# A change to a kernel

A Trainium2 kernel in raw Bass. Each change is traced through the code before it is run; then its result is given, and at the end why.

## The inputs

From the reference program:

~~~python
D_MODEL = 1024
BATCH = 1
SEQ = 128
DEPTH = 2
DEC_BATCH = 1
DEC_SEQ = 256
PAST_LEN = 128
GRID_W = 64
N_MIXERS = 2
EPS = 1e-6
N_MOD = 9
D_FF = 2816
FFN_RES = 0.5
D_RNN = 1280
RG_BLOCKS = 10
RG_BLOCK = D_RNN // RG_BLOCKS
CONV_W = 4
CONV_PAD_L = (CONV_W - 1) // 2
RG_C = 8.0
GLA_HEADS = 4
GLA_QK = D_MODEL // 2
GLA_V = D_MODEL
GLA_DK = GLA_QK // GLA_HEADS
GLA_DV = GLA_V // GLA_HEADS
GLA_RANK = 16
GLA_TAU = 16.0
GLA_CHUNK = 32
GLA_IN = 2 * GLA_QK + 2 * GLA_V + 2 * GLA_RANK
kernel_name = "hybrid_rglru_gla_diffusion_step"
~~~

The reference program's inputs, by name, type and shape:

~~~text
x_prompt: float32 [1, 128, 1024]
x_sample: float32 [1, 256, 1024]
c: float32 [1, 1024]
state_rglru: float32 [1, 1, 2, 1280]
state_gla: float32 [1, 1, 2, 4, 128, 256]
c_ctx: float32 [1024]
ada_w: float32 [2, 1024, 9216]
ada_b: float32 [2, 9216]
norm_g: float32 [2, 3, 1024]
ffn_w_in: float32 [2, 2, 1024, 5632]
ffn_w_out: float32 [2, 2, 2816, 1024]
rg_w_in: float32 [1, 1024, 2560]
rg_conv_w: float32 [1, 4, 1280]
rg_conv_b: float32 [1, 1280]
rg_w_a: float32 [1, 2, 10, 128, 128]
rg_b_a: float32 [1, 2, 1280]
rg_w_i: float32 [1, 2, 10, 128, 128]
rg_b_i: float32 [1, 2, 1280]
rg_lambda: float32 [1, 2, 1280]
rg_w_out: float32 [1, 1280, 1024]
gla_w_in: float32 [1, 1024, 3104]
gla_w_g2: float32 [1, 2, 16, 512]
gla_b_g: float32 [1, 2, 512]
gla_norm: float32 [1, 1024]
gla_w_out: float32 [1, 1024, 1024]
final_norm: float32 [1024]
~~~

## The kernel

This version passes the check below. Parts that the changes do not touch are left out, as marked.

~~~python
from contextlib import ExitStack
import numpy as np
import concourse.bass as bass
from concourse import mybir
F32 = mybir.dt.float32
F32R = mybir.dt.float32r
U8 = mybir.dt.uint8
ACT = mybir.ActivationFunctionType
ALU = mybir.AluOpType
P = 128
D = 1024
DC = D // P
TP, TS = 128, 256
T = TP + TS
GROUPS = [(0, TP, 0), (TP, TS, 1)]
# ... lines 16 to 21 left out
DR = 1280
RC = DR // P
# ... lines 24 to 50 left out
PHASES = [("ffn_in0", 2 * FC, DC * P), ("ffn_out0", 2 * DC, WMAX), ("rg", len(RG_SEQ), DC * P),
          ("rg_out", DC, RC * P),
# ... lines 53 to 78 left out
for _name, _w in [("c", 2 * DC), ("ada_b", 2 * ADA_PER_LAYER), ("norm_g", 6 * DC), ("final_g", DC),
                  ("conv_w", RC * CW), ("conv_b", RC), ("gate_b", 4 * RC), ("lam", 2 * RC), ("h0", 2 * RC),
                  ("gla_b", 2 * HEADS), ("gla_g", DC), ("wz", DC * 2 * RANK), ("ident", P)]:
# ... lines 82 to 84 left out
def build(nc, d):
# ... lines 86 to 90 left out
    with ctx:
# ... lines 92 to 103 left out
        ones = sb("ones", [P, P])
        eps = sb("eps", [P, 1])
        rgc = sb("rgc", [P, 12, 2 * RC])
        rg_state = sb("rg_state", [P, 2, RC])
# ... lines 108 to 125 left out
        gate = sb("gate", [P, RC, T], F32, rg_scope)
        y32 = sb("y32", [P, RC, T], F32, rg_scope)
# ... lines 128 to 133 left out
        y_hi = sb("y_hi", [P, RC, T], F32R, rgy_scope)
        y_lo = sb("y_lo", [P, RC, T], F32R, rgy_scope)
# ... lines 136 to 162 left out
        s_slot = [rgs[:, j, :, :] for j in range(3, 6)] + [tmp_b[:, :, :]]
# ... lines 164 to 176 left out
        bank = [ctx.enter_context(nc.psum_tensor(f"bank{i}", [P, 512], F32)) for i in range(4)]
# ... lines 178 to 196 left out
        ident = sm("ident")
# ... lines 198 to 213 left out
        w_used = sem("w_used")
# ... lines 215 to 261 left out
        rg_scanned = sem("rg_scanned")
        rg_kept = sem("rg_kept")
# ... lines 264 to 268 left out
        gelu_ready = sem("gelu_ready")
# ... lines 270 to 350 left out
        def _(sp):
# ... lines 352 to 370 left out
            for b in range(RING - 1):
                load_block(d["ffn_in"][0], 0, b)
            first_pair(2)
            sp.dma_start(extra[:, :], d["c_row"].to_broadcast([P, 2 * D])).then_inc(crow_loaded, 16)
            for k in range(3, DC):
                first_pair(k)
            load_block(d["ffn_in"][0], 0, RING - 1)
            phase("ffn_in0", d["ffn_in"][0])
            phase("ffn_out0", d["ffn_out"][0])
            for n, (kind, m) in enumerate(RG_SEQ):
                s, g = n % RING, len(gates_of(m))
                sp.wait_ge(w_split, BASE["rg"] + n - RING + 1)
                if kind == "g":
                    sp.dma_start(raw[:, s, 0:g * 4 * P].rearrange("p (a k) -> p a k", a=g),
                                 d["rg_gates"][m:m + g].rearrange("a p k -> p a k")).then_inc(w_loaded[s], 16)
                else:
                    sp.dma_start(raw[:, s, 0:DC * P], d["rg_in"][2 * m + (kind == "b")]).then_inc(w_loaded[s], 16)
            phase("rg_out", d["rg_out"])
            for f in (1, 2):
                phase(f"ffn_in{f}", d["ffn_in"][f])
                phase(f"ffn_out{f}", d["ffn_out"][f])
            for name in ("gla_qk", "gla_v", "gla_r", "gla_out"):
                phase(name, d[name])
                if name == "gla_qk":
                    sp.wait_ge(ada_used, 2 * ADA_PER_LAYER)
                    sp.dma_start(ada_raw[:, :, :].rearrange("p a b -> p (a b)"), d["s0"]).then_inc(s0_loaded, 16)
            phase("ffn_in3", d["ffn_in"][3])
            phase("ffn_out3", d["ffn_out"][3])
            for m in range(DC):
                sp.wait_ge(h_ready, 8 * 6 + m + 1)
                sp.dma_start(d["y"][:, m, :], y_out[:, m, :]).then_inc(out_done, 16)
            sp.wait_ge(out_done, 16 * DC)
            sp.wait_ge(state_out, 16 * (HEADS + 1))
        @block.gpsimd
        def _(pool):
            seq = Seq(pool, pool_seq)
            pool.memset(ones[:, :], 1.0).then_inc(consts, 1)
            pool.memset(eps[:, :], EPS).then_inc(consts, 1)
            pool.memset(reset[:, :], 1.0).then_inc(consts, 1)
            pool.wait_ge(consts, 3)
            pool.memset(reset[:, :].rearrange("p (n t) -> p n t", t=P)[:, :, 0:1], 0.0).then_inc(consts, 1)
            def ada_run(first, n):
                with pool.Fori(0, n // ADA_RING) as i:
                    for b in range(ADA_RING):
                        pool.wait_ge(ada_used, ADA_RING * i + (first + b - ADA_RING + 1))
                        pool.wait_ge(consts, 1)
                        pool.dma_start(ada_raw[:, b, :],
                                       d["ada_w"][bass.ds(ADA_RING * i + (first + b), 1)].rearrange("a p k -> p (a k)")
                                       ).then_inc(ada_loaded[b], 16)
            def ada_load(n):
                pool.wait_ge(ada_used, n - ADA_RING + 1)
                pool.dma_start(ada_raw[:, n % ADA_RING, :], d["ada_w"][n]).then_inc(ada_loaded[n % ADA_RING], 16)
            def low_y(m):
                pool.wait_ge(rg_yhi, m + 1)
                nc.gpsimd.tensor_tensor(y_lo[:, m, :], y32[:, m, :], y_hi[:, m, :].bitcast(F32),
                                        ALU.subtract).then_inc(rg_yready, 1)
            n_ada = ADA_START
            for f in (0, 1, 2):
                ada_run(n_ada, ADA_IN[f])
                n_ada += ADA_IN[f]
                if f == 0:
                    pool.wait_ge(w_used, BASE["ffn_out0"])
                    pool.dma_start(mask_in, d["masks"]).then_inc(masks_loaded, 16)
                for n in range(n_ada, n_ada + ADA_OUT):
                    ada_load(n)
                n_ada += ADA_OUT
                if f == 0:
                    for m in range(RC):
                        pool.wait_ge(rg_scanned, 2 * m + 2)
                        s = s_slot[m % len(s_slot)]
                        nc.gpsimd.tensor_copy(rg_state[:, 0, m:m + 1], s[:, 0, TP - 1:TP])
                        nc.gpsimd.tensor_copy(rg_state[:, 1, m:m + 1], s[:, 1, 0:1]).then_inc(rg_kept, 1)
                        if m >= 2:
                            low_y(m - 2)
                    for m in (RC - 2, RC - 1):
                        low_y(m)
            for hd in range(HEADS):
                pool.wait_ge(b_ready, 2 * hd + 2)
                for l, s in enumerate(LEVELS):
                    n = hd * NLEV + l
                    if n >= 4:
                        pn = n - 4
                        pool.wait_ge(s_done, pn // NLEV * (NLEV + 1) + pn % NLEV + 2)
                    f, b = (bcum[:, hd, j, :].rearrange("p (n h s) -> p n h s", h=2, s=s) for j in range(2))
                    eq, ek = (e_slot[n % 4][:, j, :].rearrange("p (n h s) -> p n h s", h=2, s=s) for j in range(2))
                    nb = T // (2 * s)
                    ref_f = f[:, :, 0, s - 1:s].to_broadcast([P, nb, s])
                    ref_b = b[:, :, 1, 0:1].to_broadcast([P, nb, s])
                    nc.gpsimd.tensor_tensor(eq[:, :, 1, :], f[:, :, 1, :], ref_f, ALU.subtract)
                    nc.gpsimd.tensor_tensor(eq[:, :, 0, :], b[:, :, 0, :], ref_b, ALU.subtract)
                    nc.gpsimd.tensor_tensor(ek[:, :, 0, :], ref_f, f[:, :, 0, :], ALU.subtract)
                    nc.gpsimd.tensor_tensor(ek[:, :, 1, :], ref_b, b[:, :, 1, :], ALU.subtract).then_inc(d_ready, 1)
        @block.tensor
        def _(pe):
            def tile(out, slot, ks, hi, lo, start, stop, at=0):
                for j, k in enumerate(ks):
                    w = slice((at + j) * P, (at + j + 1) * P)
                    pe.matmul(out, w_hi_sb[:, slot, w], hi[k], start=start and j == 0, stop=False)
                    pe.matmul(out, w_hi_sb[:, slot, w], lo[k], start=False, stop=False)
                    last = pe.matmul(out, w_lo_sb[:, slot, w], hi[k], start=False,
                                     stop=stop and j == len(ks) - 1)
                return last
            h_chunks = ([h_hi[:, k, :] for k in range(DC)], [h_lo[:, k, :] for k in range(DC)])
            a_chunks = ([a_hi[:, k, :] for k in range(FC)], [a_lo[:, k, :] for k in range(FC)])
            y_chunks = ([y_hi[:, k, :] for k in range(RC)], [y_lo[:, k, :] for k in range(RC)])
# ... lines 476 to 481 stand in the diff
                    pe.matmul(sum_ps[:, t:t + 1], ss[:, t * P:(t + 1) * P], ones[:, 0:1], start=t == 0, stop=False)
            def norm_sums(q):
                if q:
                    first_sums(q)
                    keep_busy(2)
                if q == 0:
                    pe.wait_ge(sq_ready, 1)
                    for t in range(NT):
                        pe.matmul(sum_ps[:, t:t + 1], ss[:, t * P:(t + 1) * P], ones[:, 0:1], start=t == 0, stop=False)
                else:
                    pe.wait_ge(sq_sample, q)
                for t in (1, 2, 0):
                    if t == 0:
                        pe.wait_ge(sq_ready, q + 1)
                    last = pe.matmul(sum_ps[:, t:t + 1], sq_last[:, t * P:(t + 1) * P], ones[:, 0:1], start=False,
                                     stop=t == 0)
                last.then_inc(sum_done, 1)
            def spread_factor(q):
                pe.wait_ge(factor_ready, q + 1)
                for t in range(NT):
                    last = pe.matmul(rinv[:, t * P:(t + 1) * P], rstd[:, t:t + 1].to_broadcast([P, P]), ident,
                                     start=True, stop=True)
                last.then_inc(rinv_ready, 1)
            def norm(q):
                norm_sums(q)
                keep_busy(3)
                spread_factor(q)
                if q < 6:
                    keep_busy(6)
            def arriving(base, ks, chunks, hi_ready, ready, n0, early=5, bank=bank, together=RING):
                for b in range(together):
                    pe.wait_ge(w_split, base + b + 1)
                for k in range(early):
                    w = slice(k * P, (k + 1) * P)
                    pe.wait_ge(hi_ready, n0 + k + 1)
                    if k == 0 and hi_ready is hhi_ready:
                        pe.wait_ge(h_prompt, n0 // DC + 1)
                    for b in range(together):
                        pe.matmul(bank[b][:, 0:T], w_hi_sb[:, b, w], chunks[0][k], start=k == 0, stop=False)
                        pe.matmul(bank[b][:, 0:T], w_lo_sb[:, b, w], chunks[0][k], start=False, stop=False)
                    pe.wait_ge(ready, n0 + k + 1)
                    for b in range(together):
                        pe.matmul(bank[b][:, 0:T], w_hi_sb[:, b, w], chunks[1][k], start=False, stop=False)
                pe.wait_ge(ready, n0 + len(ks))
                for b in range(together):
                    tile(bank[b][:, 0:T], b, ks[early:], *chunks, False, True, early).then_inc(w_used, 1)
                for b in range(together, RING):
                    pe.wait_ge(w_split, base + b + 1)
                    tile(bank[b][:, 0:T], b, ks, *chunks, True, True).then_inc(w_used, 1)
            def one_tile_blocks(name, chunks, ks, hi_ready, ready, n0, early=5, together=RING):
                base, n = BASE[name], COUNT[name]
                if base:
                    pe.wait_ge(drained, base)
                    arriving(base, ks, chunks, hi_ready, ready, n0, early, bank, together)
                else:
                    first_tiles(together)
                with pe.Fori(1, n // RING) as i:
                    for b in range(RING):
                        pe.wait_ge(drained, RING * i + (base + b - RING + 1))
                        pe.wait_ge(w_split, RING * i + (base + b + 1))
                        tile(bank[b][:, 0:T], b, ks, *chunks, True, True).then_inc(w_used, 1)
            def mod_row(k):
                n = ADA_BY_PE.index(k)
                pe.wait_ge(ada_first_loaded[k], 16)
                if n >= 2:
# ... lines 547 to 552 left out
            def turn_row(k):
                n = ADA_BY_PE.index(k)
                pe.wait_ge(row_copied, n + 1)
                for c in range(2):
                    last = pe.matmul(mod_bank[n % 2][:, 2 * P + 2 * c:2 * P + 2 * c + 2],
                                     ada_first[0:2, 2 * k, c * P:(c + 1) * P], ident[0:2, 0:2], start=True, stop=True)
                last.then_inc(row_turned, 1)
            def first_tiles(together):
# ... lines 561 to 567 left out
                            pe.wait_ge(w_split, b + 1)
                        pe.matmul(bank[b][:, 0:T], w_hi_sb[:, b, w], h_chunks[0][k], start=k == 0, stop=False)
                        pe.matmul(bank[b][:, 0:T], w_lo_sb[:, b, w], h_chunks[0][k], start=False, stop=False)
                    pe.wait_ge(h_ready, k + 1)
                    for b in range(together):
                        last = pe.matmul(bank[b][:, 0:T], w_hi_sb[:, b, w], h_chunks[1][k], start=False, stop=k == DC - 1)
                        if k == DC - 1:
                            last.then_inc(w_used, 1)
                pe.wait_ge(consts, 1)
                for _ in range(16):
                    pe.matmul(bank[6][:, 0:P], ones[:, :], ones[:, :], start=True, stop=True)
                pe.wait_ge(csil_ready, 1)
                mod_row(0)
                mod_row(1)
                turn_row(0)
                keep_busy(8)
                norm_sums(0)
                turn_row(1)
                spread_factor(0)
                mod_row(2)
                part(0)
                turn_row(2)
                part(1)
                mod_row(4)
                part(2)
                turn_row(4)
                mod_row(6)
                part(3)
                turn_row(6)
                mod_row(7)
                part(4)
                turn_row(7)
                part(5)
                part(6)
                part(7)
                for b in range(together, RING):
                    pe.wait_ge(w_split, b + 1)
                    tile(bank[b][:, 0:T], b, range(DC), *h_chunks, True, True).then_inc(w_used, 1)
            def ffn_out(f):
                base, n = BASE[f"ffn_out{f}"], COUNT[f"ffn_out{f}"]
                with pe.Fori(0, n // RING) as i:
                    for b in range(RING):
                        half, t = b % 2, b // 2
                        if half == 0:
                            pe.wait_ge(drained, RING * i + (base + b - 2))
                        if b == 1:
                            pe.wait_ge(a_ready, FC * (f + 1))
                        pe.wait_ge(w_split, RING * i + (base + b + 1))
                        tile(bank[t][:, 0:T], b, range(KH * half, KH * half + KH), *a_chunks,
                             half == 0, half == 1).then_inc(w_used, 1)
            def ffn(f, q):
                if q:
                    norm(q)
                one_tile_blocks(f"ffn_in{f}", h_chunks, range(DC), hhi_ready, h_ready, DC * q, DC - 1, RING - 1)
                pe.wait_ge(a_ready, FC * f + KH)
                ffn_out(f)
            ffn(0, 0)
            norm(1)
            base = BASE["rg"]
            pe.wait_ge(drained, base)
            arriving(base, range(DC), h_chunks, hhi_ready, h_ready, DC, DC - 1, bank, RING - 1)
            for n, (kind, m) in enumerate(RG_SEQ):
                if n < RING:
                    continue
                pe.wait_ge(w_split, base + n + 1)
                if kind == "g":
# ... lines 634 to 639 stand in the diff
                            if mm and t == 2:
                                pe.wait_ge(rg_p, mm)
                            last = tile(bank[out][:, 0:T], n % RING, [0], [xc_hi[:, mm % 3, :]], [xc_lo[:, mm % 3, :]],
                                        True, True, at + t)
                            if t == 3 and mm == gates_of(m)[-1]:
                                last.then_inc(w_used, 1)
                            else:
                                last.then_inc(gate_done, 1)
                    continue
                if kind == "x":
                    out = X_BANK[m]
                    pe.wait_ge(conv_done, X_AFTER_CONV[m])
                else:
                    out = B_BANK[m]
                    if m in B_AFTER_CONV:
                        pe.wait_ge(conv_done, B_AFTER_CONV[m])
                    else:
# ... lines 657 to 662 stand in the diff
            pe.wait_ge(gelu_ready, RC)
            for b in range(RING, DC):
                pe.wait_ge(w_split, base + b + 1)
                tile(bank[b - RING][:, 0:T], b % RING, range(RC), *y_chunks, True, True).then_inc(w_used, 1)
            ffn(1, 2)
            ffn(2, 3)
            norm(4)
            base = BASE["gla_qk"]
            pe.wait_ge(drained, base)
            arriving(base, range(DC), h_chunks, hhi_ready, h_ready, DC * 4, DC - 1, bank, RING - 1)
            for k in range(DC):
                w = slice(2 * RANK * k, 2 * RANK * k + P)
                pe.matmul(bank[4][:, 0:T], wz_hi[:, w], h_hi[:, k, :], start=k == 0, stop=False)
                pe.matmul(bank[4][:, 0:T], wz_hi[:, w], h_lo[:, k, :], start=False, stop=False)
                last = pe.matmul(bank[4][:, 0:T], wz_lo[:, w], h_hi[:, k, :], start=False, stop=k == DC - 1)
            last.then_inc(z_done, 1)
            for b in range(RING, DC):
                pe.wait_ge(drained, base + b - RING + 1)
                pe.wait_ge(w_split, base + b + 1)
                tile(bank[b % RING][:, 0:T], b % RING, range(DC), *h_chunks, True, True).then_inc(w_used, 1)
                if b == RING:
                    pe.wait_ge(z_copied, 1)
                    pe.wait_ge(wg2_loaded, 16)
                for u in ZZ_AT[b - RING]:
                    hd, dr = u // 2, u % 2
                    if u >= 4:
                        pe.wait_ge(zz_drained, u - 3)
                    pe.matmul(bank[4 + u % 4][:, 0:T], wg2[:, dr, hd * P:(hd + 1) * P], zT, start=True,
                              stop=True).then_inc(zz_done, 1)
            def value_part(b, t):
                base = BASE["gla_v"]
                if t == 0:
                    pe.wait_ge(w_split, base + b + 1)
                    if b == 0:
                        pe.wait_ge(drained, base)
                s = b % RING
                tok = slice(t * P, (t + 1) * P)
                if b == 0 and t == NT - 1:
                    pe.wait_ge(zz_drained, 2 * HEADS)
                for half in range(2):
                    out = bank[V_BANKS[2 * t + half]][:, :]
                    c = slice(512 * half, 512 * half + 512)
                    pe.matmul(out, h_hi[:, b, tok], w_hi_sb[:, s, c], start=b == 0, stop=False)
                    pe.matmul(out, h_hi[:, b, tok], w_lo_sb[:, s, c], start=False, stop=False)
                    last = pe.matmul(out, h_lo[:, b, tok], w_hi_sb[:, s, c], start=False, stop=b == DC - 1)
                if t == NT - 1:
                    last.then_inc(w_used, 1)
            def r_part(b, half):
                if half == 0:
                    if b < 2:
                        pe.wait_ge(v_copied, b + 1)
                    else:
                        pe.wait_ge(r_copied, b - 1)
                    pe.wait_ge(w_split, BASE["gla_r"] + b + 1)
                ks = range(DC // 2 * half, DC // 2 * half + DC // 2)
                last = tile(bank[b % 2][:, 0:T], b % RING, ks, *h_chunks, half == 0, half == 1, ks[0])
                if half:
                    last.then_inc(w_used, 1)
            def level(n):
                hd, l = divmod(n, NLEV + 1)
                if n >= 2:
                    pe.wait_ge(s_drained, n - 1)
                else:
                    pe.wait_ge(zz_drained, 2 * HEADS)
                if l:
# ... lines 728 to 735 left out
            def turn_keys(hd):
# ... lines 737 to 741 left out
                for j in range(4):
                    last = pe.transpose(bank[2][:, j * P:(j + 1) * P], kbar[:, j, :], ident)
# ... lines 744 to 775 left out
            def output_sums(hd, r_blocks):
# ... lines 777 to 779 left out
                for t in range(NT):
                    tok = slice(t * P, (t + 1) * P)
                    out = osum_ps[hd][:, t:t + 1]
                    pe.matmul(out, ss[:, tok], ones[:, 0:1], start=True, stop=False)
                    last = pe.matmul(out, sq[:, tok], ones[:, 0:1], start=False, stop=True)
                last.then_inc(osum_done, 1)
            def spread(hd):
# ... lines 787 to 791 left out
                for t in range(NT):
                    n = hd * NT + t
                    last = pe.matmul(bank[4 + hd][:, t * P:(t + 1) * P], rstd[:, n:n + 1].to_broadcast([P, P]), ident,
# ... lines 795 to 854 left out
        def _(act):
# ... lines 856 to 865 left out
            def ahead(n):
                if n + RING < BLOCKS:
                    hi_of(n + RING)
            def norm_stats(q):
                nc.scalar.preload_act_table_set("sqrt_and_others")
                act.wait_ge(x_sample, q)
                A(sq_last[:, TP:T], x[:, DC - 1, TP:T], ACT.Square).then_inc(sq_sample, 1)
                act.wait_ge(x_ready, DC * q)
                A(sq_last[:, 0:TP], x[:, DC - 1, 0:TP], ACT.Square).then_inc(sq_ready, 1)
# ... lines 875 to 903 left out
            def first_phase():
                act.wait_ge(small_loaded, 16)
                A(csil[:, :, :], csm, ACT.Silu).then_inc(csil_ready, 1)
                nc.scalar.preload_act_table_set("sqrt_and_others")
# ... lines 908 to 920 left out
                nc.scalar.preload_act_table_set("silu_and_others")
# ... lines 922 to 940 left out
            def norm_apply(q, tables):
                nc.scalar.preload_act_table_set(tables)
# ... lines 943 to 1019 left out
            def copy_keys(hd):
# ... lines 1021 to 1024 left out
                for j in range(2):
                    last = A(qfb[:, j, :], bcum[:, hd, j, TP:T], ACT.Exp, scale=1.0 / TAU)
# ... lines 1027 to 1062 left out
            def gates(m):
                n = block_of(m)
                a, s = a_slot[m % 4], s_slot[m % 4]
                col = [slice(dr * RC + m, dr * RC + m + 1) for dr in range(2)]
# ... lines 1067 to 1070 left out
                for dr in range(2):
# ... lines 1072 to 1078 left out
                    if m >= 4:
                        act.wait_ge(rg_yc, m - 3)
                        act.wait_ge(rg_kept, m - 3)
# ... lines 1082 to 1085 left out
            def root(m):
                act.wait_ge(gate_read, 4 * m + 4)
                A(s_slot[m % 4], s_slot[m % 4], ACT.Sqrt, scale=0.25).then_inc(rg_root, 1)
            def gelu(m):
                act.wait_ge(w_used, base + RG_AT["b", m] + 1)
                A(gate[:, m, :], bank[B_BANK[m]][:, 0:T], ACT.Gelu_apprx_tanh).then_inc(gelu_ready, 1)
# ... lines 1092 to 1109 left out
            nc.scalar.preload_act_table_set("sqrt_and_others")
            root(0)
            ahead(base + 5)
            root(1)
            high_xc(3)
            ahead(base + 6)
            high_xc(4)
            nc.scalar.preload_act_table_set("gelu_apprx_tanh_and_others")
            gelu(0)
            ahead(base + 7)
            centre_tap(5)
            ahead(base + 8)
            nc.scalar.preload_act_table_set("exp_and_others")
            gates(2)
            ahead(base + 9)
            centre_tap(6)
            gates(3)
            nc.scalar.preload_act_table_set("sqrt_and_others")
            root(2)
            ahead(base + 10)
            root(3)
            ahead(base + 11)
            nc.scalar.preload_act_table_set("gelu_apprx_tanh_and_others")
            gelu(1)
            ahead(base + 12)
            high_xc(5)
            gelu(2)
            high_xc(6)
            ahead(base + 13)
            centre_tap(7)
            high_y(0)
            ahead(base + 14)
            ahead(base + 15)
            gelu(3)
            nc.scalar.preload_act_table_set("exp_and_others")
            gates(4)
            ahead(base + 16)
            centre_tap(8)
            ahead(base + 17)
            gates(5)
            nc.scalar.preload_act_table_set("sqrt_and_others")
            root(4)
            root(5)
            high_xc(7)
            high_y(1)
            centre_tap(9)
            ahead(base + 18)
            high_xc(8)
            nc.scalar.preload_act_table_set("gelu_apprx_tanh_and_others")
            gelu(4)
            ahead(base + 19)
            gelu(5)
            ahead(base + 20)
            high_xc(9)
            nc.scalar.preload_act_table_set("exp_and_others")
            gates(6)
            ahead(base + 21)
            ahead(base + 22)
            high_y(2)
            gates(7)
            ahead(base + 23)
            nc.scalar.preload_act_table_set("sqrt_and_others")
            root(6)
            ahead(base + 24)
            ahead(base + 25)
            root(7)
            nc.scalar.preload_act_table_set("exp_and_others")
            gates(8)
            ahead(base + 26)
            gates(9)
            ahead(base + 27)
# ... lines 1181 to 1198 stand in the diff
            act.dma_start(d["rg_state"], rg_state[:, :, :]).then_inc(state_out, 16)
            only_weights("rg_out", 2, 1)
            norm(2, "silu_and_others")
            ffn_in(1)
            only_weights("ffn_out1", 3, 2)
            norm(3, "silu_and_others")
            ffn_in(2)
            only_weights("ffn_out2", 4, 2)
            norm(4, "natural_log_exp_and_others")
            act.dma_start(wg2[:, :, :], d["wg2"]).then_inc(wg2_loaded, 16)
            for b in range(RING):
                ahead(BASE["gla_qk"] + b)
            act.wait_ge(z_done, 1)
            A(zT, bank[4][0:2 * RANK, 0:T], ACT.Copy).then_inc(z_copied, 1)
            for b in range(RING, DC):
                n = BASE["gla_qk"] + b
                act.wait_ge(w_used, n + 1)
                act.wait_ge(drained, n)
                A(qk[:, b // 2, b % 2, :], bank[b % RING][:, 0:T], ACT.Copy,
                  scale=1.0 if b % 2 else QSCALE).then_inc(drained, 1)
                ahead(n)
                for u0 in ZZ_AT[b - RING][::2]:
                    made = seq.value()
                    for u in (u0, u0 + 1):
                        act.wait_ge(zz_done, u + 1)
                        if u >= 4:
                            act.wait_ge(b_ready, u - 3)
                        seq.mark(A(zz_tmp[u % 4], bank[4 + u % 4][:, 0:T], ACT.Abs,
                                   bias=gla_b[:, u % 2, u // 2:u // 2 + 1]))
                    for u in (u0, u0 + 1):
                        act.wait_ge(act_seq, made + 1 + u % 2)
                        seq.mark(A(zz_tmp[u % 4], zz_tmp[u % 4], ACT.Exp, scale=-1.0))
                    for u in (u0, u0 + 1):
                        act.wait_ge(act_seq, made + 3 + u % 2)
                        A(zz_tmp[u % 4], zz_tmp[u % 4], ACT.Ln, bias=1.0).then_inc(sp_ready, 1)
                if b >= DC - 2:
                    level_exp(LEVELS_AT[0][b - DC + 3])
            for s in range(2 * DC):
                if s == DC:
                    nc.scalar.preload_act_table_set("exp_and_others")
                if s - 1 in OUT_AT:
                    copy_outputs(OUT_AT.index(s - 1))
                if s - 1 in TURN_AT:
                    copy_keys(TURN_AT.index(s - 1))
                if s in TURN_AT:
                    key_factors(TURN_AT.index(s))
                for n in LEVELS_AT[s + 1][:2]:
                    level_exp(n)
                if s in STATE_AT:
                    copy_states(STATE_AT.index(s))
                if s == 2 * DC - 1:
                    for m in range(4):
                        high_og(m)
                    nc.scalar.preload_act_table_set("exp_and_others")
                    r_gate(DC - 1)
                    nc.scalar.preload_act_table_set("sqrt_and_others")
                    og_std(HEADS, (HEADS - 1) * NT, HEADS * NT, osum_ps[HEADS - 1])
                    for m in (4, 5):
                        high_og(m)
                    ahead(BASE["gla_v"] + s)
                    break
                ahead(BASE["gla_v"] + s)
                if s == DC - 1:
                    act.wait_ge(w_used, BASE["gla_r"])
                    for j in range(3):
# ... lines 1264 to 1269 left out
                if s == SUM_AT[-1]:
                    nc.scalar.preload_act_table_set("sqrt_and_others")
# ... lines 1272 to 1280 left out
        def _(dve):
# ... lines 1282 to 1290 left out
            def ahead(n):
                if n + RING < BLOCKS:
                    lo_of(n + RING)
# ... lines 1294 to 1352 left out
            def scaled(q, m):
# ... lines 1354 to 1361 left out
                if m == 0:
                    layer, j = layer_of(q)
                    dve.wait_ge(y_ready, DC * q + 1)
                    V.tensor_scalar(h_hi[:, 0, 0:TP], tmp_a[:, 0, 0:TP], mod[:, layer, 3 * j * DC, 0:1], None,
# ... lines 1366 to 1547 left out
            first_phase()
            n_ada = ADA_START
            ffn_in(0, n_ada)
            take_mods(n_ada, n_ada + ADA_IN[0], n_ada + ADA_IN[0])
            n_ada += ADA_IN[0]
            make_halfgate(0)
            make_gain(1)
            rg_constants()
            ffn_out(0, n_ada)
            norm(1, n_ada, ADA_OUT)
            n_ada += ADA_OUT
            base = BASE["rg"]
            taken = Seq(dve, conv_step)
            def taps(m):
                dve.wait_ge(tap_ready, m + 1)
                out, ps = xc[:, m % 4, :], bank[X_BANK[m]][:, 0:T]
                out3, ps3 = (v.rearrange("p (a b) -> p a b", a=NT) for v in (out, ps))
                for k in (0, 2, 3):
                    s = k - 1
                    w = conv_w[:, m, k:k + 1]
                    to, fr = (slice(1, P), slice(0, P - 1)) if s < 0 else (slice(0, P - s), slice(s, P))
                    V.scalar_tensor_tensor(out3[:, :, to], ps3[:, :, fr], w, out3[:, :, to], ALU.mult, ALU.add)
                    to = slice(2 * P, 2 * P + 1) if s < 0 else slice(2 * P - s, 2 * P)
                    fr = slice(2 * P - 1, 2 * P) if s < 0 else slice(2 * P, 2 * P + s)
                    last = V.scalar_tensor_tensor(out[:, to], ps[:, fr], w, out[:, to], ALU.mult, ALU.add)
                    if k < 3:
                        taken.step(last)
                    else:
                        last.then_inc(conv_done, 1)
            def low_xc(m):
                dve.wait_ge(xchi_ready, m + 1)
                V.tensor_tensor(xc_lo[:, m % 3, :], xc[:, m % 4, :], xc_hi[:, m % 3, :].bitcast(F32),
                                ALU.subtract).then_inc(xc_ready, 1)
            def gated(m):
                dve.wait_ge(tanh_i, 2 * m + 2)
                if m >= 3:
                    dve.wait_ge(rg_scanned, 2 * m - 4)
                ti = wide[:, :].rearrange("p (a b) -> p a b", a=2)[:, :, 0:T]
                xs = xc[:, m % 4:m % 4 + 1, :].to_broadcast([P, 2, T])
                V.scalar_tensor_tensor(u_slot[m % 3], ti, 1.0, xs, ALU.add, ALU.mult).then_inc(rg_p, 1)
            def coefficient(m):
                s = s_slot[m % 4]
                dve.wait_ge(rg_root, m + 1)
                V.scalar_tensor_tensor(s, a_slot[m % 4], 1.0, s, ALU.add, ALU.mult).then_inc(rg_q, 1)
            def driven(m):
                u = u_slot[m % 3]
                dve.wait_ge(rg_q, m + 1)
                dve.wait_ge(rg_p, m + 1)
                V.tensor_tensor(u, u, s_slot[m % 4], ALU.mult).then_inc(rg_u, 1)
            def from_state(m):
                u, a = u_slot[m % 3], a_slot[m % 4]
                dve.wait_ge(rg_u, m + 1)
                V.scalar_tensor_tensor(u[:, 0, TP:TP + 1], a[:, 0, TP:TP + 1], h0[:, 0, m:m + 1],
                                       u[:, 0, TP:TP + 1], ALU.mult, ALU.add).then_inc(rg_first, 1)
            def cut(m):
                a = a_slot[m % 4].rearrange("p d t -> p (d t)")
                dve.wait_ge(rg_first, m + 1)
                V.memset(a[:, TP:TP + T:T - 1], 0.0).then_inc(rg_cut, 1)
            def scans(m):
                u, a, s = u_slot[m % 3], a_slot[m % 4], s_slot[m % 4]
                dve.wait_ge(rg_cut, m + 1)
                for dr in range(2):
                    t = slice(None, None, -1) if dr else slice(None)
                    V.tensor_tensor_scan(s[:, dr, t], a[:, dr, t], u[:, dr, t], h0[:, 1, m:m + 1] if dr else 0.0,
                                         ALU.mult, ALU.add).then_inc(rg_scanned, 1)
            def both_ways(m):
                s = s_slot[m % 4]
                dve.wait_ge(rg_scanned, 2 * m + 2)
                V.tensor_tensor(a_slot[m % 4][:, 0, :], s[:, 0, :], s[:, 1, :], ALU.add).then_inc(rg_sum, 1)
            def outputs(m):
                dve.wait_ge(rg_sum, m + 1)
                dve.wait_ge(gelu_ready, m + 1)
                V.tensor_tensor(y32[:, m, :], a_slot[m % 4][:, 0, :], gate[:, m, :], ALU.mult).then_inc(rg_yc, 1)
            taps(0)
            ahead(base + 0)
            taps(1)
            low_xc(0)
            ahead(base + 1)
            ahead(base + 2)
            low_xc(1)
            taps(2)
            gated(0)
            ahead(base + 3)
            taps(3)
            gated(1)
            taps(4)
            low_xc(2)
            ahead(base + 4)
            ahead(base + 5)
            low_xc(3)
            coefficient(0)
            ahead(base + 6)
            low_xc(4)
            driven(0)
            taps(5)
            ahead(base + 7)
            coefficient(1)
            from_state(0)
            gated(2)
            driven(1)
            from_state(1)
            ahead(base + 8)
            ahead(base + 9)
            cut(0)
            scans(0)
            taps(6)
            coefficient(2)
            both_ways(0)
            coefficient(3)
            ahead(base + 10)
            gated(3)
            ahead(base + 11)
            cut(1)
            outputs(0)
            driven(2)
            ahead(base + 12)
            scans(1)
            from_state(2)
            driven(3)
            ahead(base + 13)
            both_ways(1)
            ahead(base + 14)
            outputs(1)
            taps(7)
            gated(4)
            low_xc(5)
            cut(2)
            ahead(base + 15)
            low_xc(6)
            ahead(base + 16)
            scans(2)
            from_state(3)
            both_ways(2)
            ahead(base + 17)
            outputs(2)
            gated(5)
            taps(8)
            coefficient(4)
            taps(9)
            ahead(base + 18)
            cut(3)
            driven(4)
            from_state(4)
            cut(4)
            ahead(base + 19)
            scans(3)
            coefficient(5)
            both_ways(3)
            ahead(base + 20)
            driven(5)
            low_xc(7)
            from_state(5)
            gated(6)
            outputs(3)
            ahead(base + 21)
            ahead(base + 22)
            low_xc(8)
            cut(5)
            low_xc(9)
            scans(4)
            both_ways(4)
            ahead(base + 23)
            outputs(4)
            gated(7)
            coefficient(6)
            scans(5)
            ahead(base + 24)
            both_ways(5)
            driven(6)
            ahead(base + 25)
            coefficient(7)
            gated(8)
            from_state(6)
            driven(7)
            cut(6)
            outputs(5)
# ... lines 1724 to 1733 stand in the diff
            from_state(8)
            coefficient(9)
            driven(9)
            both_ways(7)
            cut(8)
            from_state(9)
            outputs(6)
            scans(8)
            cut(9)
            scans(9)
            both_ways(8)
            outputs(7)
            both_ways(9)
            outputs(8)
            outputs(9)
            V.sem_inc(drained, len(RG_SEQ))
            mixer_out("rg_out", 0, 1, 2, [4, 5, 6, 7, 0, 1, 2, 3])
            norm(2)
            for f in (1, 2):
                ffn_in(f, n_ada)
                take_mods(n_ada, n_ada + ADA_IN[f], n_ada + ADA_IN[f])
                n_ada += ADA_IN[f]
                make_gain(f + 2)
                if f == 1:
                    make_halfgate(1)
                ffn_out(f, n_ada)
                norm(f + 2, n_ada, ADA_OUT)
                n_ada += ADA_OUT
            dve.wait_ge(consts, 4)
            def take_qk(b):
                dve.wait_ge(w_used, BASE["gla_qk"] + b + 1)
                V.tensor_scalar(qk[:, b // 2, b % 2, :], bank[b % RING][:, 0:T], 1.0 if b % 2 else QSCALE, None,
                                ALU.mult).then_inc(drained, 1)
            for b in range(RING):
                take_qk(b)
                ahead(BASE["gla_qk"] + b)
            for b in range(RING, DC):
                ahead(BASE["gla_qk"] + b)
                for u0 in ZZ_AT[b - RING][::2]:
                    hd = u0 // 2
                    if hd:
                        dve.wait_ge(b_ready, u0)
                    for dr in range(2):
                        dve.wait_ge(sp_ready, u0 + dr + 1)
                        V.tensor_scalar(tmp_b[:, dr, 0:T], bank[4 + (u0 + dr) % 4][:, 0:T], gla_b[:, dr, hd:hd + 1],
                                        0.0, ALU.add, ALU.min).then_inc(zz_drained, 1)
                    made = seq.value()
                    for dr in range(2):
                        dve.wait_ge(zz_drained, u0 + dr + 1)
                        lg = tmp_b[:, dr, 0:T]
                        seq.mark(V.tensor_tensor(lg, lg, zz_tmp[(u0 + dr) % 4], ALU.subtract))
                    for dr in range(2):
                        dve.wait_ge(dve_seq, made + dr + 1)
                        back = slice(None, None, -1) if dr else slice(None)
                        V.tensor_tensor_scan(bcum[:, hd, dr, back], reset[:, :], tmp_b[:, dr, 0:T][:, back],
                                             0.0, ALU.mult, ALU.add).then_inc(b_ready, 1)
            dve.wait_ge(b_ready, 2 * HEADS)
            for j, (dr, t) in enumerate(((0, P - 1), (1, 0), (0, 2 * P - 1), (1, 2 * P))):
                last = V.tensor_scalar(bl[:, :, j], bcum[:, :, dr, t], 1.0 / TAU, None, ALU.mult)
            last.then_inc(bl_ready, 1)
            dve.wait_ge(masks_made, 1)
            def merge(n):
                hd, l = divmod(n, NLEV + 1)
                buf = score_buf[hd % 3]
                dve.wait_ge(s_done, n + 1)
# ... lines 1799 to 1852 left out
            for s in range(2 * DC):
                here, ahead_of = list(LEVELS_AT[s]), list(LEVELS_AT[s + 1])
                if s - 1 in TURN_AT:
                    hd = TURN_AT.index(s - 1)
                    dve.wait_ge(qe_ready, hd + 1)
                    qs = qk[:, hd, 0:1, TP:T].to_broadcast([P, 2, TS])
# ... lines 1859 to 1905 left out
def lay_out(i):
# ... lines 1907 to 1917 left out
    both = i["ada_w"][0][:, 0:2 * D].reshape(DC, P, 2, DC, P)[:, :, ::-1]
# ... lines 1919 to 1930 left out
    w = m_tiles(i["rg_w_in"][0]).reshape(2, RC, P, DC * P)
    o["rg_in"] = c_(np.stack([w[1], w[0]], axis=1).reshape(2 * RC, P, DC * P))
    g = np.stack([i["rg_w_a"][0], i["rg_w_i"][0]])
    o["rg_gates"] = c_(g.transpose(2, 3, 0, 1, 4).reshape(RC, P, 4 * P))
# ... lines 1935 to 1949 left out
    parts = {"c": np.stack([cols(i["c_ctx"]), cols(i["c"][0])], axis=-1), "ada_b": cols(i["ada_b"]),
# ... lines 1951 to 1954 left out
             "wz": wz, "ident": np.eye(P, dtype=np.float32)}
    o["small"] = c_(np.concatenate([parts[k].reshape(P, -1) for k in SMALL], axis=1))
    return o
def kernel(**inputs):
# ... lines 1959 to 1964 left out
    outs = {"y": (P, DC, T), "rg_state": (P, 2, RC), "gla_state": (HEADS, P, 2, DV)}
# ... lines 1966 to 1973 left out
    return c_(y[None, :TP]), c_(y[None, TP:]), c_(rg), c_(gla)
~~~

## The check

Each version is built for the chip and then run in the instruction-level simulator with its race detector on. The run must end, and the outputs must be finite and agree with the reference within bounds. A version can fail by a data race, a semaphore race, a deadlock, NaN or inf, wrong values, a read of memory that it has not written, or a refusal by the build. The simulator fills memory that was never written with NaN and refuses most reads of bytes that still belong to an earlier tile. The race detector takes semaphore waits and drains, with what follows from them, as order. Queue order serves between TensorE's matmuls and transposes, except in the row-tile case below; on another engine it does not order a compute instruction's write after an earlier compute instruction's read, whatever the distance. It also counts as data races, when nothing orders them, two engines on one PSUM bank and 32-partition quadrant, reads included; two matmuls from different row tiles of one tiling mode into one bank and quadrant; and two Pool instructions in which different Q7 cores both read or both write the same 16 partitions, the cores being counted from each operand's start partition. A wait on an engine's compute instruction covers its earlier compute instructions. Most reads of SBUF or PSUM bytes last written under another tensor's name are refused, padding included.

## Change 1, to the kernel above

~~~diff
--- before.py
+++ after.py
@@ -476,6 +476,9 @@
             def keep_busy(n):
                 for _ in range(n):
                     pe.matmul(bank[7][:, 0:P], ones[:, :], ident, start=True, stop=True)
+            def keep_clock(n):
+                for _ in range(n):
+                    pe.matmul(bank[0][:, T:512], ones[:, :], ident, start=True, stop=True)
             def first_sums(q):
                 pe.wait_ge(sq_added, (DC - 2) * (q + 1))
                 for t in range(NT):
@@ -634,6 +637,8 @@
                     for mm in gates_of(m):
                         pe.wait_ge(xc_ready, mm + 1)
                         at = 4 * (mm - m)
+                        if mm == RC - 1:
+                            keep_clock(16)
                         for t, out in enumerate((6, 7, 4, 5)):
                             if mm and t == 0:
                                 pe.wait_ge(gate_read, 4 * mm)
@@ -657,6 +662,7 @@
                         pe.wait_ge(gelu_ready, B_AFTER_GELU[m])
                 tile(bank[out][:, 0:T], n % RING, range(DC), *h_chunks, True, True).then_inc(w_used, 1)
             base = BASE["rg_out"]
+            keep_clock(18)
             pe.wait_ge(gate_read, 4 * RC)
             pe.wait_ge(rg_p, RC)
             arriving(base, range(RC), y_chunks, rg_yhi, rg_yready, 0, RC - 2, bank[4:8])
@@ -1181,18 +1187,16 @@
             high_y(3)
             nc.scalar.preload_act_table_set("sqrt_and_others")
             root(8)
+            root(9)
             nc.scalar.preload_act_table_set("gelu_apprx_tanh_and_others")
             gelu(6)
             high_y(4)
-            nc.scalar.preload_act_table_set("sqrt_and_others")
-            root(9)
-            nc.scalar.preload_act_table_set("gelu_apprx_tanh_and_others")
             gelu(7)
             gelu(8)
+            gelu(9)
             high_y(5)
             high_y(6)
             high_y(7)
-            gelu(9)
             high_y(8)
             high_y(9)
             act.wait_ge(rg_kept, RC)
@@ -1724,10 +1728,10 @@
             ahead(base + 26)
             scans(6)
             gated(9)
-            ahead(base + 27)
             from_state(7)
             cut(7)
             both_ways(6)
+            ahead(base + 27)
             scans(7)
             coefficient(8)
             driven(8)
~~~

### Trace

1. The hunks in order.
 - `keep_clock(n)` is new: fp32 matmuls of `ones` by `ident` into `bank[0][:, T:512]`, with no wait and no increment.
 - In the gate loop, `keep_clock(16)` is added when `mm == RC - 1`, after the `xc_ready` wait.
 - Before rg_out, `keep_clock(18)` is added ahead of `pe.wait_ge(gate_read, 4 * RC)`.
 - On ACT, `root(9)` moves up behind `root(8)`, `gelu(9)` moves ahead of `high_y(5)`, and one pair of table preloads goes.
 - On DVE, `ahead(base + 27)` moves behind `both_ways(6)`.

2. Operands of `keep_clock`. T = 384, so the output is columns 384..511: 128 fp32 values inside bank 0's 512. `ones` and `ident` are the operands that `keep_busy` uses. `ones` was set by Pool under `consts`, and `first_tiles` waits for that on PE. `start=True` clears bits over the whole bank but leaves data alone, as the Trainium skill's PSUM page says. A finished result in columns 0..383 therefore keeps its values. The operands are legal and written.

3. Can `keep_clock(16)` meet a reader of bank 0 still at work? It follows `xc_ready >= 10`, which `low_xc(9)` increments. On DVE, `taps(0)`..`taps(9)` all stand before `low_xc(9)`, so those reads are covered. `low_xc(9)` waits on `xchi_ready`, reached by ACT's `high_xc(9)`, which stands after `gelu(0)`..`gelu(5)` and `centre_tap(9)`. Those reads are covered too. Later ACT readers are `gelu(6)`..`gelu(9)`, all behind `gates(9)`, which consumes the gate 9 matmuls issued after these 16; its wait lines are left out, but it must await that result. The first burst is fenced on both sides.

4. Who still needs bank 0 at `keep_clock(18)`? Gate outputs go to banks 6, 7, 4, 5, and rg_out's first four tiles use `bank[4:8]` with only `gate_read` and `rg_p` awaited ahead of `arriving`. Pending b results must then lie in banks 0..3, and `pe.wait_ge(gelu_ready, RC)` guards exactly `bank[b - RING]`, banks 0..3.

5. Is one of b6..b9 in bank 0? The tables `B_BANK` and `RG_SEQ` are left out. ACT, however, runs `ahead(base + 27)` before `gelu(6)`; that refills the slot of RG block 27, the last of the 28 (20 projections and 8 gate loads, matching `ahead` from 0 to 27). The refill must await that block's matmuls, although the body of `hi_of` is left out. Hence no b block can be waiting for `gelu(6)` or later, or ACT and PE would block each other. All of b6, b7, b8, b9 are in PSUM, unread, before `gelu(6)` starts. Four live results outside banks 4..7 occupy banks 0, 1, 2, 3, one each. Bank 0 holds one of them.

6. Does anything order that gelu against `keep_clock(18)`? PE's last relevant waits are `gate_read >= 36`, `rg_p >= 9` and `w_split` up to the last RG block. None rises through `gelu(6)` or later, which lie behind `gates(9)` on ACT. The waits for `gate_read 40`, `rg_p 10` and `gelu_ready 10` all come after the burst. In the other direction, `act.wait_ge(w_used, base + RG_AT["b", m] + 1)` is met by b's own matmul, issued before the burst; the 18 matmuls increment nothing. PE writes columns 384..511 and ACT reads `bank[B_BANK[m]][:, 0:T]` on all partitions. Bytes are disjoint, but bank and quadrants are shared; the PSUM page counts a different address in the same bank and quadrant as a collision.

7. Moved ACT calls. `root(9)` needs `gate_read >= 40`, which `gates(9)`, earlier on ACT, supplies. It runs under the sqrt table. `gelu(9)` needs b9's `w_used`, already reached by step 5. It writes `gate[:, 9, :]`, which `outputs(9)` awaits through `gelu_ready`. No wait cycle appears.

8. Moved DVE call. `from_state(7)`, `cut(7)` and `both_ways(6)` wait on `driven(7)`, `from_state(7)` and `scans(6)`, all earlier on DVE. None needs rg_out block 3, so delaying its low half only delays what waits on `w_split`, PE and SP.

9. Weighing: the value paths and the semaphore progress hold. The burst before rg_out has no wait separating it from the gelu that still reads bank 0. That lack of order holds on every schedule, so the forecast is a race reported on PSUM bank 0 between PE and ACT; the remaining doubt is the unprinted bank table.

Verdict before the run: it fails with a data race (chance of passing: 12 in 100).

### Result

The version failed with a data race.

~~~text
PsumBankConflict: PSUM bank conflict (core 0): Activation READ(bank0) and the earlier PE WRITE(bank0) both use PSUM bank 0, partitions 0-31, and nothing orders them: the earlier instruction is PE instruction #2331 and engine Activation is only synchronized with PE instructions through #2313.
Prior Instruction I-2452 :  PE Matmult out=[dt.float32@bank0_set+384:[[512, 128], [1, 128]]] in=[dt.float32@small_set+618:[[746, 128], [1, 128]], dt.float32@ones_set:[[128, 128], [1, 128]]] start_tensor_calc=True stop_tensor_calc=True tile_size=(128, 128) tile_position=(0, 0) 
Current Instruction I-5855 : ACT Activation wait:S[w_used]>=83 out=[dt.float32@gate_set+2304:[[3840, 128], [1, 384]]] in=[dt.float32@bank0_set:[[512, 128], [1, 384]], 0, 1, 0] func=ActivationFunctionType.Gelu_apprx_tanh  update:S[gelu_ready]++1
~~~

## Trying a fix

Steps 5 and 6 found it. Offset 2304 of `gate_set` is 6 * 384, so the ACT reader is `gelu(6)`. PE's #2331 is likely the last of `keep_clock(18)`, since #2313 plus 18 gives it. A repair needs a bank whose readers are awaited: bank 7, after `gate_read` 40.

~~~diff
--- before.py
+++ after.py
@@ -663,6 +663,6 @@
                 tile(bank[out][:, 0:T], n % RING, range(DC), *h_chunks, True, True).then_inc(w_used, 1)
             base = BASE["rg_out"]
-            keep_clock(18)
             pe.wait_ge(gate_read, 4 * RC)
+            keep_busy(18)
             pe.wait_ge(rg_p, RC)
             arriving(base, range(RC), y_chunks, rg_yhi, rg_yready, 0, RC - 2, bank[4:8])
~~~

Bank 7 is a gate output, and the gate loop already rewrites it behind the same kind of `gate_read` wait, so 40 covers its last reader. `arriving` overwrites it later on PE, in queue order. Banks 0 to 3 stay untouched while `gelu(6)` to `gelu(9)` read. `keep_clock(16)` stays, fenced by `xc_ready` and the gate 9 results. No wait is added. The remaining risk is a second fault in the moved ACT and DVE calls, which the trace found ordered. Chance of passing: 90 in 100.

The patched version passed the check.

The run confirms that the patched order satisfies the race detector, and it shows no second fault; the patched version was not run on a chip. The patch cures the fault with no new wait. It gives up the filler during the wait for `gate_read` 40: the 18 matmuls now start only after that count, ahead of the wait for `rg_p` 10. That this count covers bank 7's last reader rests on left-out lines of `gates`. No run tested the moved ACT and DVE calls alone.

## Why change 1 failed

The rule that decides it is the one on bank and quadrant in the Trainium skill's PSUM page: disjoint columns do not separate two engines. Before the change, PE's next writer of bank 0 there came after `pe.wait_ge(gelu_ready, RC)`.

By the same page, an overlap on trn2 raises `PSUM_COLLISION` and mostly gives the reader wrong data. Whether the two overlap on a chip depends on timing, which no run here measured.

The trace in hindsight. Step 6 decided it, and it holds: the burst precedes every wait that could order it after the late gelus. The result settles the doubt that step 5 left, the unprinted `B_BANK`: `B_BANK[6]` is 0. Step 5 rested on left-out `hi_of`, `RG_SEQ` and `B_BANK`; steps 3 and 7 rested on left-out lines of `gates`. The patched version keeps `keep_clock(16)` in bank 0 and the moved ACT and DVE calls, and it passes, which fits steps 3, 7 and 8.

To carry over. When filler matmuls are added to unused columns of a PSUM bank, check that every other engine's read or write in the same bank and quadrant is ordered against them, by a semaphore wait or a drain or what follows from one, because accesses to disjoint columns of one bank and quadrant can still collide.
